# A change to a kernel

A Trainium2 kernel in raw Bass. Each change is traced through the code before it is run; then its result is given, and at the end why.

## The inputs

From the reference program:

~~~python
D_MODEL = 1024
BATCH = 1
SEQ = 512
DEPTH = 1
EPS = 1e-6
CONV_WIDTH = 4
N_BRANCHES = 3
GMLP_WIDTH = D_MODEL
GMLP_GROUPS = 8
GMLP_GROUP_DIM = GMLP_WIDTH // GMLP_GROUPS
GMLP_CHUNK = 128
LRU_WIDTH = D_MODEL
LRU_HEADS = 8
LRU_HEAD_DIM = LRU_WIDTH // LRU_HEADS
LRU_C = 8.0
SSD_WIDTH = D_MODEL
SSD_HEAD_DIM = 64
SSD_HEADS = SSD_WIDTH // SSD_HEAD_DIM
SSD_GROUPS = 4
SSD_HEADS_PER_GROUP = SSD_HEADS // SSD_GROUPS
SSD_STATE = 128
SSD_CHUNK = 128
SSD_CONV_DIM = SSD_WIDTH + 2 * SSD_GROUPS * SSD_STATE
MLP_HIDDEN = 4 * D_MODEL
GMLP_IN = 2 * GMLP_WIDTH
LRU_IN = 2 * LRU_WIDTH
SSD_IN = SSD_WIDTH + SSD_CONV_DIM + SSD_HEADS
GATE_IN = N_BRANCHES * D_MODEL
D_IN = GMLP_IN + LRU_IN + SSD_IN + GATE_IN
SPLIT_POINTS = (GMLP_IN,
                GMLP_IN + LRU_IN,
                GMLP_IN + LRU_IN + SSD_WIDTH,
                GMLP_IN + LRU_IN + SSD_WIDTH + SSD_CONV_DIM,
                GMLP_IN + LRU_IN + SSD_IN)
DEPTH_2 = 2
MEM_LEN = 256
D_FF = 2816
def setup_inputs(seed=0):
    out = dict(first_inputs(seed))
    for name, value in second_inputs(seed + 1).items():
        if name != "x":
            out[name + "_2"] = value
    return out
def setup_inputs(seed=0):
    import zlib
    import numpy as np
    out = dict(_drawn_inputs(seed))
    spreads = {}
    factors = {'lru_b_r': 5.982,
     'lru_b_i': 3.912,
     'ffn1_norm_2': 5.429,
     'mix_norm_2': 3.491,
     'conf_dw_b_2': 6.214,
     'conf_ln_g_2': 36.245,
     'conf_ln_b_2': 36.623,
     'xa_norm_2': 8.0,
     'mem_norm_2': 8.0,
     'ffn2_norm_2': 8.0,
     'final_norm_2': 32.283}
    for name, (base, spread) in spreads.items():
        noise = np.random.default_rng([zlib.crc32(name.encode()), seed]).standard_normal(out[name].shape)
        drawn = base * np.exp(spread * noise) if base else spread * noise
        out[name] = __import__('jax').numpy.asarray(drawn.astype(out[name].dtype))
    for name, factor in factors.items():
        out[name] = (out[name] * factor).astype(out[name].dtype)
    return out
~~~

## The kernel

This version passes the check below. Parts that the changes do not touch are left out, as marked.

~~~python
from contextlib import ExitStack
import numpy as np
import concourse.bass as bass
from concourse import mybir
P = 128
S = 512
D = 1024
KT = D // P
NB = S // P
MEM = 256
EPS = 1e-6
LN_EPS_2 = 1e-5
# ... lines 13 to 19 left out
IDX_SCALE = 0.0625
CONV_TAPS = 31
# ... lines 22 to 37 left out
for _b, _items in enumerate(BATCHES):
    _r = 0
    for _n, _c in _items:
        COL[_n] = _b * P + _r
        _r += _c
    assert _r <= P
SLOTS = [("lru", 0), ("lru", 1)] + [x for _i in range(6) for x in (("ga", _i), ("lru", _i + 2))] + [("ga", 6), ("ga", 7)]
PHASES = [("dt", 1, 8), ("v", 4, 8), ("u", 4, 8)] + [(f"{_n}{_i}", 1, 8) for _n, _i in SLOTS] + [("xbc", 8, 8), ("gb", 8, 8),
          ("z", 4, 8), ("cgate", 4, 8), ("cmix", 4, 8), ("wo", 4, 8)]
for _p in range(4):
    PHASES += [(f"up{_p}", 4, 8), (f"down{_p}", 4, 8)]
# ... lines 49 to 55 stand in the diff
        PHASES += [(f"f2u{_l}{_i}", _n, 8), (f"f2d{_l}{_i}", 4, _n)]
P0, NPAIR, KTS = {}, {}, {}
_at = 0
for _name, _n, _k in PHASES:
    P0[_name], NPAIR[_name], KTS[_name] = _at, _n, _k
# ... lines 61 to 66 stand in the diff
TURN = (6.28125, 0.001934051513671875, 1.2556659146e-06)
def three_dmas(name):
    return name.startswith("kidx")
# ... lines 70 to 80 left out
for _name, _n, _k in PHASES:
# ... lines 82 to 85 left out
for _name, _n, _k in PHASES:
    for _i in range(_n):
# ... lines 88 to 108 left out
        self.sem, self.name, self.n = sem, name, 0
    def mark(self, *key):
        self.n += 1
        Signal.marks[self.name, key] = self.n
        return 1
    def at(self, *key):
        return Signal.marks.get((self.name, key), 1)
def cut(t, i, n=S):
    if isinstance(i, int):
        return t[:, i * n:(i + 1) * n]
    return t[:, bass.ds(i * n, n)]
def build_program(nc, A, out):
    names = [n for n, _, _ in PHASES]
    last_pair = TOTAL - 1
    with ExitStack() as ctx:
        def sb(name, shape, dt=F32):
            return ctx.enter_context(nc.sbuf_tensor(name, shape, dt))
        def sem(name):
            return ctx.enter_context(nc.semaphore(name))
        def signal(name):
            return Signal(sem(name), name)
        raw = sb("raw", [P, 2, KT, 256])
        w_hi = sb("w_hi", [P, 2, KT, P], F32R)
        w_lo = sb("w_lo", [P, 2, KT, P], F32R)
# ... lines 133 to 139 left out
        ident, ones, causal, rot, qcausal = (consts[:, i * P:(i + 1) * P] for i in range(5))
# ... lines 141 to 143 left out
        stat = sb("stat", [P, S])
        rstd = sb("rstd", [P, S])
        small = sb("small", [P, 256])
        size = 37 * S + 8
        arena = sb("arena", [P, size])
        def tmp(i, n=S):
            return temps[:, i * S:i * S + n]
        def at(off, *shape):
            n = int(np.prod(shape))
            assert off + n <= size, (off, shape, size)
            v = arena[:, off:off + n]
            if len(shape) == 1:
                return v
            dims = "abcd"[:len(shape)]
            return v.rearrange(f"p ({' '.join(dims)}) -> p {' '.join(dims)}", **dict(zip(dims[:-1], shape[:-1])))
# ... lines 159 to 162 left out
        G = [ctx.enter_context(nc.psum_tensor(f"G{i}", [P, S], F32)) for i in range(4)]
        B = [ctx.enter_context(nc.psum_tensor(f"B{i}", [P, S], F32)) for i in range(4)] + G
        s_load = [sem("s_load0"), sem("s_load1")]
        s_whi, s_wlo = sem("s_weights_hi"), sem("s_weights_lo")
        s_mm, s_free = sem("s_panels_multiplied"), sem("s_pairs_evacuated")
# ... lines 168 to 173 left out
        full = signal("s_bank_full")
        norm_a, norm_v = signal("s_norm_act"), signal("s_norm_vector")
# ... lines 176 to 183 left out
        rope_v = signal("s_rope")
        conv_v, conv_a, conv_p = signal("s_conv_vector"), signal("s_conv_act"), signal("s_conv_pool")
        dsa_v, dsa_a = signal("s_dsa_vector"), signal("s_dsa_act")
        kv_a = signal("s_memory_keys_act")
        xa_v, xa_a = signal("s_cross_vector"), signal("s_cross_act")
        s_dve, s_act = sem("s_vector_chain"), sem("s_act_chain")
        s_row, s_rows_out = [sem(f"s_head_row{i}") for i in range(2)], sem("s_rows_out")
        loads_free = signal("s_loads_free")
        T = S
# ... lines 193 to 227 left out
        memn = arena[:, 0:8 * MEM]
        sincos = at(4 * T, 2, T)
        mem_in = at(6 * T, 2, D)
        mem_t = arena[:, 10 * T:14 * T]
        ang = [at((14 + i) * T, T) for i in range(5)]
# ... lines 233 to 242 stand in the diff
        cv = [at((35 + k) * T, T) for k in range(2)]
        score, work = at(29 * T, T), at(30 * T, T)
        relus = [at(31 * T, T), at(32 * T, T)]
        bias = [qcausal, tmp(0, 2 * P), at(26 * T + 64, 3 * P), work]
        p_tiles, pt_tiles = [at(x * T, T) for x in (31, 28, 29)], [at(x * T, T) for x in (32, 27)]
        o_tok = rstd
        p_sums, p_inverse = small[:, 16:32], small[:, 32:48]
# ... lines 250 to 256 stand in the diff
        xpt = [at((27 + 2 * i) * T, 2, S) for i in range(2)]
        def source(name, i):
            nk = KTS[name]
            l = int(name[-1]) if name[-1].isdigit() else 0
            def columns(W, c0, r0=0):
                v = W[r0:r0 + nk * P, bass.ds(c0, 256)].rearrange("(k p) n -> p k n", p=P)
                hk = nk // 2
                return [((slice(0, hk), slice(0, 256)), v[:, 0:hk, :]), ((slice(hk, nk), slice(0, 256)), v[:, hk:nk, :])]
# ... lines 265 to 289 left out
            if name[0] == "f":
                layer, part = int(name[3]), int(name[4])
# ... lines 292 to 297 left out
            if n == "kidx":
                v = w2[:, 3072:3136].rearrange("(k p) n -> p k n", p=P)
                w = w2[:, 3136:3140].rearrange("(k p) n -> p k n", p=P)
                return [((slice(0, 8), slice(0, 64)), v), ((slice(0, 8), slice(64, P)), v),
                        ((slice(0, 8), slice(P, P + 4)), w)]
            first = {"conv": 0, "q": 1280, "k": 1792, "vv": 2304, "qidx": 2816}
            if n in first:
                return columns(w2, i * 256 + first[n])
            W, c0 = {"mwo": ("w_out_2", 0), "xk": ("xa_wkv_2", 0), "xv": ("xa_wkv_2", D), "xq": ("xa_wq_2", 0),
                     "xo": ("xa_wo_2", 0)}[n]
            return columns(A[W][l], i * 256 + c0)
# ... lines 309 to 327 stand in the diff
            r = 0
            for n, c in BATCHES[b]:
                v = A[n]
# ... lines 331 to 339 left out
        tap_buffers = [tmp(1), stat[:, :], tmp(4), tmp(5)]
# ... lines 341 to 347 left out
        def normed_for(name):
            return (y_hi, y_lo) if side_of(name) else (xn_hi, xn_lo)
# ... lines 350 to 392 left out
        def ssd_pe(pe, take, turn, panel_of_gb):
            rows_in, rest_in = (0,), (1, 2, 3, 6, 7, 0)
            def row(hh):
                g, r = hh // 4, hh % 4
                bank = take(("row", g, r), (ssd_v, ("seg", g, r)), rows_in)
# ... lines 398 to 400 left out
            for g in range(4):
# ... lines 402 to 407 left out
                bank = take(("cb", g), (ssd_v, ("cb", g)), rest_in)
# ... lines 409 to 415 left out
                for o in range(2):
                    bank = take(("st", g, o), (ssd_v, ("st", g, o)), rest_in)
# ... lines 418 to 421 left out
                for r in range(4):
                    if r % 2 == 0:
                        bank = take(("y", g, r // 2), (ssd_v, ("y", g, r // 2)), rest_in)
# ... lines 425 to 440 left out
        def dsa_pe(pe, l, take, turn, half_kv, rotate, part_of_mixed):
            score_in, turned_in, sums_in, out_in = (2, 3), (6, 7), (0,), ((1,), (0,))
            def scores(s):
                b, hh = steps[s]
                w = (b + 1) * P
                if b == 0:
                    pe.wait_ge(rope_v.sem, rope_v.at("tile", l, "k", hh // 2))
# ... lines 448 to 453 left out
            def sums(step):
                bank = take(("cln", l, step), (conv_v, ("stat", l, step)), sums_in)
                for k in range(2):
                    if step:
                        pe.wait_ge(conv_v.sem, conv_v.at("summand", l, step, k))
                    else:
                        pe.wait_ge(conv_p.sem, conv_p.at("add", l, adds["conf", CONV_TAPS - 1, k]))
                    m = pe.matmul(bank[:, :], ones, cv[k] if step == 0 else tmp(4 + k), start=k == 0, stop=k == 1)
                m.then_inc(full.sem, full.mark("cln", l, step))
            def turn_out(b):
                pe.wait_ge(dsa_v.sem, dsa_v.at("o", l, b))
# ... lines 465 to 474 stand in the diff
                    sums(0)
                if i == square_step:
# ... lines 477 to 479 left out
                if i >= 0:
# ... lines 481 to 483 left out
                    pe.wait_ge(dsa_a.sem, dsa_a.at("pt", l, i))
# ... lines 485 to 490 left out
                if 0 <= i + 1 < len(steps):
                    pe.wait_ge(dsa_a.sem, dsa_a.at("exp", l, i + 1))
# ... lines 493 to 500 left out
        def cross_pe(pe, l, take, turn, half_query, part_of_output):
# ... lines 502 to 504 left out
            def scores(s):
# ... lines 506 to 508 left out
                bank = take(("xs", l, s), (xa_a, ("exp", l, s)), score_in)
# ... lines 510 to 544 left out
        def _(pe):
# ... lines 546 to 554 left out
            def take(key, until, among=None):
                if among:
                    b = among[banks.get(among, 0) % len(among)]
                    banks[among] = banks.get(among, 0) + 1
                else:
                    b = banks["next"] % banks["count"]
                    banks["next"] += 1
                if banks["until"][b] is not None:
                    s_, k_ = banks["until"][b]
                    pe.wait_ge(s_.sem, s_.at(*k_))
                banks["until"][b] = until
                BANK[key] = b
                return B[b]
            def turn(key, blocks, until, among=None):
                bank, m = take(key, until, among), None
                for o, src in enumerate(blocks):
                    m = pe.transpose(bank[0:src.shape[1], o * P:o * P + src.shape[0]], src,
                                     ident[0:src.shape[0], 0:src.shape[0]])
                m.then_inc(full.sem, full.mark(*key))
# ... lines 574 to 599 left out
            def norm_pe(r, n=S):
                bank = take(("norm", r), (norm_v, ("var", r)))
# ... lines 602 to 629 left out
                pe.wait_ge(norm_v.sem, norm_v.at("lo", 0, kt))
# ... lines 631 to 634 left out
            def turn_x(i, k):
# ... lines 636 to 641 left out
                if (i, k) == (2, 1):
                    pe.wait_ge(ssd_v.sem, ssd_v.at("ends"))
                    bank = take(("ends",), (ssd_a, ("ends",)))
# ... lines 645 to 661 left out
            def mix(groups):
                pe.wait_ge(gmlp_v.sem, gmlp_v.at("normed", NB - 1))
                for g in groups:
                    bank = take(("mix", g), (gmlp_v, ("mixed", g)))
# ... lines 666 to 670 left out
            def lru_gates(jj):
                if jj == 0:
                    pe.wait_ge(s_lw, 32)
                pe.wait_ge(lru_v.sem, lru_v.at("conv", jj))
                for g in range(2):
                    bank = take(("ri", jj, g), (lru_a, ("ri", jj, g)))
# ... lines 677 to 681 left out
                     by_tile(gmlp_v, ("lo",), 1) if (name, i) == ("ga", 0) else None,
# ... lines 683 to 687 left out
            def half_kv(l, x):
# ... lines 689 to 695 left out
                hi, lo = normed_for(name)
# ... lines 697 to 704 left out
            def half_query(l, x):
# ... lines 706 to 712 left out
                hi, lo = normed_for(f"xq{l}")
                for kt in range(4 * (x % 2), 4 * (x % 2) + 4):
                    if x < 2:
                        pe.wait_ge(norm_v.sem, norm_v.at("lo", 6 + 5 * l, kt))
# ... lines 717 to 721 left out
            def part_of_mixed(l, k, tiles):
# ... lines 723 to 729 left out
                hi, lo = inner_of(f"mwo{l}")
                for kt in tiles:
                    if kt < 2:
                        pe.wait_ge(conv_v.sem, conv_v.at("lo", l, kt))
# ... lines 734 to 738 left out
            def part_of_output(l, k, tiles):
# ... lines 740 to 743 left out
                hi, lo = inner_of(f"xo{l}")
                for kt in tiles:
                    pe.wait_ge(xa_v.sem, xa_v.at("lo", l, kt))
# ... lines 747 to 751 left out
            def panel_of_gb(p):
# ... lines 753 to 755 left out
                    pe.wait_ge(lru_v.sem, lru_v.at("lo", KT - 1))
# ... lines 757 to 760 left out
                pe.wait_ge(s_wlo, 2 * n + k + 1)
                panel(k, G[k], *(branch if k else normed), tile_order("gb", i), S).then_inc(s_mm, 1)
# ... lines 763 to 765 left out
            def group_sums(g):
                bank = take(("zsum", g), (z_v, ("var", g)))
# ... lines 768 to 776 left out
                gemm(f"up{p}", xn, ready=None if p else by_tile(norm_v, ("lo", 1)), after=None if p else sums_after_first(1))
                gemm(f"down{p}", y, ready=y_ready(BASE[f"down{p}"][2], 8))
            def both_sums(i, k):
                if (i, k) == (0, 0):
                    norm_pe(2)
                    bank = take(("norm", 4), (norm_v, ("var", 4)))
                    pe.wait_ge(norm_v.sem, norm_v.at("summed", 4, KT - 1))
                    pe.matmul(bank[:, :], ones, tmp(4), start=True, stop=True).then_inc(full.sem, full.mark("norm", 4))
# ... lines 785 to 792 left out
            def out_first_half(i, k):
                if (i, k) == (2, 1):
                    pe.wait_ge(norm_a.sem, norm_a.at("gained", 3))
                    for t in range(NB):
                        turn(("out", t, 0), [cut(h_gained, j)[:, t * P:(t + 1) * P] for j in range(4)], (turn_a, ("out", t, 0)))
            def rotate(l, key, among=None):
                kind_, t = key
                pe.wait_ge(s_free, P0[{"qi": "qidx", "ki": "kidx"}.get(kind_, kind_) + str(l)] + t // 2 + 1)
# ... lines 801 to 818 stand in the diff
                    pe.wait_ge(rope_v.sem, rope_v.at("tile", l, "qi", 1))
                    for i in heads:
                        o = 64 * (i % 2)
                        bank = take(("idx", l, b, i), (dsa_a, ("idx", l, b, i)))
                        pe.matmul(bank[:, 0:w], cut(qi, i // 2)[o:o + 64, b * P:(b + 1) * P], ki[o:o + 64, 0:w],
                                  start=True, stop=True).then_inc(full.sem, full.mark("idx", l, b, i))
            for l in range(2):
                def ffn(f, r):
                    for part in range(3):
                        first, last = (f, l, part) == ("f1", 0, 0), (f, l, part) == ("f2", 1, 2)
                        gemm(f"{f}u{l}{part}", normed_for(f"{f}u{l}{part}"), ready=None if part else by_tile(norm_v, ("lo", 2 if first else r)),
                             after=None if part else both_sums if first else sums_after_first(r))
                        gemm(f"{f}d{l}{part}", inner_of(f"{f}d{l}{part}"), ready=y_ready(BASE[f"{f}d{l}{part}"][2], FFN_PARTS[part]),
                             after=memory if first else out_first_half if last else None, unroll=first or last)
                r = 4 + 5 * l
# ... lines 834 to 842 stand in the diff
                    n = P0[f"mwo{l}"] + i
                    pair(f"mwo{l}", i, n, n % 2, inner_of(f"mwo{l}"), inner_of(f"mwo{l}"), S)
                for x in range(4):
# ... lines 846 to 858 left out
            bank = take(("norm", 14), (norm_v, ("var", 14)))
            pe.wait_ge(norm_v.sem, norm_v.at("summed", 14, KT - 1))
# ... lines 861 to 864 left out
            pe.wait_ge(norm_a.sem, norm_a.at("gained", KT - 1))
# ... lines 866 to 870 left out
        def ssd_act(act, link, after_panel_of_gb):
            for g in range(4):
# ... lines 873 to 877 left out
                def exponentials(r):
# ... lines 879 to 884 left out
                    part = slice(64 * (r % 2), 64 * (r % 2) + 64)
# ... lines 886 to 896 left out
        def tap_product(act, l, kind_, t, k):
            if kind_ == "conf":
                src, w, acc = av[k][:, t:t + S], col("conf_dw_2", (l * CONV_TAPS + t) * 2 + k), cv[k]
                act.wait_ge(s_free, P0[f"conv{l}"] + 2)
            else:
                src, w, acc = hc[k][:, t:t + S], col("sc_dw_2", (l * 3 + t) * 2 + k), tmp(2 + k)
# ... lines 903 to 907 left out
            else:
                a = adds[kind_, t, k]
                if a >= 4:
                    act.wait_ge(conv_p.sem, conv_p.at("add", l, a - 4))
                ins = act.activation(tap_buffers[a % 4], src, ACT.Copy, scale=w)
            ins.then_inc(conv_a.sem, conv_a.mark("product", l, kind_, t, k))
        def mem_hi(act, l, j):
            act.activation(cut(normed_for(f"xk{l}")[0], j)[:, 0:MEM], cut(memn, j, MEM), ACT.Copy, scale=col("mem_norm_2", 8 * l + j))\
               .then_inc(norm_a.sem, norm_a.mark("mem_hi", l, j))
        def dsa_act(act, l, prep, product):
# ... lines 918 to 925 stand in the diff
                ins = act.activation(dst, G[k][:, 0:MEM], ACT.Copy)
                if k:
                    ins.then_inc(s_free, 1)
                else:
                    ins.then_inc(kv_a.sem, kv_a.mark("out", l, p))
            for i in range(-2, len(steps)):
                s, p = i + 2, kv_finished(i)
                if s < len(steps):
# ... lines 934 to 936 left out
                    act.activation(att_p(s)[:, 0:w], att_p(s)[:, 0:w], ACT.Exp, scale=-1.0, bias=small[:, s % 4:s % 4 + 1],
                                   accum_out=p_sums[:, c:c + 1]).then_inc(dsa_a.sem, dsa_a.mark("exp", l, s))
# ... lines 939 to 942 left out
                if 0 <= s < len(steps):
                    w = (steps[s][0] + 1) * P
                    act.wait_ge(full.sem, full.at("p", l, s))
                    if s == 1:
                        act.wait_ge(conv_p.sem, conv_p.at("short", l, 1))
                    act.activation(att_pt(s)[:, 0:w], B[BANK.get(("p", l, s), 0)][:, 0:w], ACT.Copy)\
                       .then_inc(dsa_a.sem, dsa_a.mark("pt", l, s))
# ... lines 950 to 956 left out
                if i == short_step:
                    for k in range(2):
                        act.wait_ge(conv_p.sem, conv_p.at("short", l, k))
                        act.activation(cut(mixed_, 2 + k), tmp(2 + k), ACT.Copy).then_inc(conv_a.sem, conv_a.mark("hi", l, 2 + k))
                if i >= 11 and (i - 11) % 8 == 0:
                    out_hi(act, l, (i - 11) // 8)
                if i == root_step:
                    act.wait_ge(conv_v.sem, conv_v.at("stat", l, 1))
                    act.activation(stat[:, :], stat[:, :], ACT.Sqrt).then_inc(conv_a.sem, conv_a.mark("std", l))
# ... lines 966 to 973 left out
                act.activation(cut(mixed_, k), cv[k], ACT.Copy).then_inc(conv_a.sem, conv_a.mark("hi", l, k))
# ... lines 975 to 981 left out
        def cross_act(act, l, prep):
            for i in range(-2, len(cross_steps)):
# ... lines 984 to 1009 left out
                if i >= 0 and cross_steps[i][1] == NB - 1:
                    x = cross_steps[i][0]
                    for d in range(2):
                        act.wait_ge(full.sem, full.at("xo", l, x, d))
                        act.activation(cut(inner_of(f"xo{l}")[0], 2 * x + d), B[BANK.get(("xo", l, x, d), 0)][:, :], ACT.Copy)\
                           .then_inc(xa_a.sem, xa_a.mark("hi", l, 2 * x + d))
        @block.scalar
        def _(act):
# ... lines 1018 to 1021 left out
                act.wait_ge(s_act, chain[0])
            def prep(n, q, landed, k):
                if isinstance(n, int) and n + 1 > last_pair:
# ... lines 1025 to 1031 stand in the diff
                def body(i, n, q, landed):
                    for k in range(2):
                        prep(n, q, landed, k)
                        if k == 0 and (not isinstance(n, int) or n >= 1):
                            act.wait_ge(s_free, n)
                        product(n, k)
                        ins = store(i, k, G[2 * q + k])
# ... lines 1039 to 1059 left out
            def swiglu(name, r=None):
                def body(i, n, q, landed):
                    prep(n, q, landed, 0)
                    if name == "f1u00" and isinstance(i, int) and i == 0:
                        act.wait_ge(norm_v.sem, norm_v.at("var", 4))
                        act.activation(tmp(4), tmp(4), ACT.Sqrt).then_inc(norm_a.sem, norm_a.mark("std", 4))
# ... lines 1066 to 1072 left out
                    act.activation(cut(inner_of(name)[0], i), tmp(2 + q), ACT.Copy).then_inc(s_yh, 1)
# ... lines 1074 to 1083 left out
                act.activation(stat[:, 0:n], stat[:, 0:n], ACT.Sqrt).then_inc(norm_a.sem, norm_a.mark("std", r))
# ... lines 1085 to 1087 left out
                       .then_inc(norm_a.sem, norm_a.mark("hi", r, j))
# ... lines 1089 to 1125 left out
            act.activation(x_sums, x_sums, ACT.Sqrt).then_inc(norm_a.sem, norm_a.mark("std", 0))
            act.wait_ge(norm_v.sem, norm_v.at("rstd", 0))
# ... lines 1128 to 1136 left out
                   .then_inc(norm_a.sem, norm_a.mark("hi", 0, j))
# ... lines 1138 to 1190 left out
                        act.activation(small[:, 0:4], small[:, 0:4], ACT.Sqrt).then_inc(gmlp_a.sem, gmlp_a.mark("std"))
# ... lines 1192 to 1194 left out
                    act.activation(cut(b_hi, g), tmp(4 + g % 2), ACT.Copy).then_inc(gmlp_a.sem, gmlp_a.mark("hi", g))
# ... lines 1196 to 1202 left out
                act.wait_ge(lru_v.sem, lru_v.at("conv", j - 2) if j >= 2 else lru_v.at("pads"))
# ... lines 1204 to 1239 left out
                act.activation(cut(b_hi, j), cut(lru_y, j), ACT.Copy).then_inc(lru_a.sem, lru_a.mark("hi", j))
# ... lines 1241 to 1264 left out
                    act.wait_ge(xbc_v.sem, xbc_v.at("conv", j))
                    if j == 8:
                        act.wait_ge(lru_v.sem, lru_v.at("lo", KT - 1))
# ... lines 1268 to 1290 left out
                act.activation(stat[:, :], stat[:, :], ACT.Sqrt).then_inc(z_a.sem, z_a.mark("std", g))
# ... lines 1292 to 1294 left out
                    act.activation(cut(b_hi, 2 * g + k), tmp(4 + k), ACT.Copy).then_inc(z_a.sem, z_a.mark("hi", 2 * g + k))
# ... lines 1296 to 1349 left out
            def memory(i, k, n):
                if (i, k) == (1, 0):
                    act.wait_ge(turn_v.sem, turn_v.at("mem", 6))
                    act.activation(temps[:, 0:KT * MEM], mem_t, ACT.Square).then_inc(norm_a.sem, norm_a.mark("square", 3))
# ... lines 1354 to 1359 left out
            for l in range(2):
# ... lines 1361 to 1374 left out
                for p, (name, i, k) in enumerate(mix):
# ... lines 1376 to 1382 left out
                    if name in ("qidx", "q", "k"):
                        if k == 0:
                            act.wait_ge(s_free, n)
                        product(n, k)
                        dst = cut(qi if name == "qidx" else qkv, 2 * i + k + (4 if name == "k" else 0))
                        ins = act.activation(dst, G[2 * (n % 2) + k][:, :], ACT.Copy)
                        if k == 1:
                            ins.then_inc(s_free, 1)
# ... lines 1391 to 1401 stand in the diff
                        for x in heads:
                            act.wait_ge(full.sem, full.at("idx", l, b, x))
                            if x >= 2 or b >= 2:
                                act.wait_ge(dsa_v.sem, dsa_v.at("idx", l, *((b, x - 2) if x >= 2 else (b - 1, x + 2))))
                            act.activation(relus[x % 2][:, 0:w], B[BANK.get(("idx", l, b, x), 0)][:, 0:w], ACT.Relu,
                                           scale=IDX_SCALE).then_inc(dsa_a.sem, dsa_a.mark("idx", l, b, x))
# ... lines 1408 to 1421 left out
            act.activation(x_sums, x_sums, ACT.Sqrt).then_inc(norm_a.sem, norm_a.mark("std", 14))
            act.wait_ge(norm_v.sem, norm_v.at("rstd", 14))
# ... lines 1424 to 1427 left out
        def ssd_dve(dve, link, after_panel_of_gb):
            dve.tensor_scalar(half_bias, par[:, COL["b_gate"] + 8:COL["b_gate"] + 16], 0.5, None, ALU.mult)\
               .then_inc(ssd_v.sem, ssd_v.mark("half_bias"))
            dve.wait_ge(xbc_v.sem, xbc_v.at("conv", 15))
# ... lines 1432 to 1511 left out
        def rope(dve, link, l, key, part):
            x = rope_tile(key)
            dve.wait_ge(full.sem, full.at("rot", l, *key))
            dve.tensor_tensor(part, B[BANK.get(("rot", l) + key, 0)][:, :], sincos_r[:, 1, :], ALU.mult)\
               .then_inc(rope_v.sem, rope_v.mark("rot", l, *key))
            link(dve.tensor_tensor(x, x, sincos_r[:, 0, :], ALU.mult))
            dve.tensor_tensor(x, x, part, ALU.add).then_inc(rope_v.sem, rope_v.mark("tile", l, *key))
            dve.wait_ge(rope_v.sem, rope_v.at("tile", l, *key))
# ... lines 1520 to 1541 left out
        def mem_lo(dve, l, j):
            hi, lo = normed_for(f"xk{l}")
# ... lines 1544 to 1547 left out
        def dsa_dve(dve, link, l, lo_of, prep_lo):
            mixed_ = inner_of(f"mwo{l}")
            def mean():
                dve.wait_ge(full.sem, full.at("cln", l, 0))
                dve.tensor_scalar(stat[:, :], B[BANK.get(("cln", l, 0), 0)][:, :], 1.0 / 256, None, ALU.mult)\
                   .then_inc(conv_v.sem, conv_v.mark("stat", l, 0))
                dve.wait_ge(conv_v.sem, conv_v.at("stat", l, 0))
# ... lines 1555 to 1557 left out
            def maximum(s):
# ... lines 1559 to 1563 left out
                if s == 1:
                    dve.wait_ge(conv_p.sem, conv_p.at("short", l, 1))
# ... lines 1566 to 1569 left out
            def out_tok(b):
                c = 8 * (b % 2)
                dve.wait_ge(full.sem, full.at("o", l, b, HEADS2 - 1))
                dve.wait_ge(dsa_a.sem, dsa_a.at("exp", l, 8 * b + HEADS2 - 1))
# ... lines 1574 to 1583 left out
            for i in range(-3, len(steps)):
                if i == square_step + 1:
                    dve.wait_ge(full.sem, full.at("cln", l, 1))
                    dve.tensor_scalar(stat[:, :], B[BANK.get(("cln", l, 1), 0)][:, :], 1.0 / 256, LN_EPS_2, ALU.mult, ALU.add)\
# ... lines 1588 to 1595 stand in the diff
                if p is not None:
                    name, _, k, n = kv_panel(l, p)
                    prep_lo(n, n % 2, k)
                if i in last_selection:
                    select(dve, link, 3, (last_selection[i],))
                if i >= 11 and (i - 11) % 8 == 0:
                    out_lo((i - 11) // 8)
                if i == short_step + 1:
                    for k in range(2):
                        dve.wait_ge(conv_a.sem, conv_a.at("hi", l, 2 + k))
# ... lines 1606 to 1608 left out
                if i == root_step + 1:
                    dve.wait_ge(conv_a.sem, conv_a.at("std", l))
                    link(dve.reciprocal(stat[:, :], stat[:, :]))
                    for k in range(2):
                        dve.tensor_tensor(cv[k], cv[k], stat[:, :], ALU.mult).then_inc(conv_v.sem, conv_v.mark("ln", l, k))
            out_tok(NB - 1)
            out_lo(NB - 1)
            for k in range(2):
                dve.wait_ge(conv_a.sem, conv_a.at("hi", l, k))
                lo_of(cut(mixed_[1], k), cv[k], cut(mixed_[0], k)).then_inc(conv_v.sem, conv_v.mark("lo", l, k))
        def cross_dve(dve, link, l, lo_of, prep_lo, query):
# ... lines 1620 to 1625 left out
            for i in range(-2, len(cross_steps)):
# ... lines 1627 to 1638 left out
                if i >= 0 and cross_steps[i][1] == NB - 1:
                    x = cross_steps[i][0]
                    for d in range(2):
                        dve.wait_ge(xa_a.sem, xa_a.at("hi", l, 2 * x + d))
                        lo_of(cut(inner_of(f"xo{l}")[1], 2 * x + d), B[BANK.get(("xo", l, x, d), 0)][:, :],
                              cut(inner_of(f"xo{l}")[0], 2 * x + d))\
                            .then_inc(xa_v.sem, xa_v.mark("lo", l, 2 * x + d))
        @block.vector
        def _(dve):
# ... lines 1648 to 1652 left out
            def chained(name, body, per_pair, unroll, peel=0, extra=0):
# ... lines 1654 to 1660 left out
                loop_pairs(dve, name, wrapped, unroll=unroll, peel=peel)
                count["n"], count["more"] = base + per_pair * NPAIR[name] + extra, 0
            def prep_lo(n, q, k):
# ... lines 1664 to 1671 stand in the diff
                        prep_lo(n, q, k)
                        if extra:
                            extra(2 * i + k)
                loop_pairs(dve, name, body, unroll=bool(extra) or P0[name] < 2)
            def product(n, k):
                dve.wait_ge(s_mm, 2 * n + (k + 1))
            def lo_of(dst, value, hi):
# ... lines 1679 to 1712 left out
            def norm_tile(r, j, gain=None, g0=0):
                if gain:
                    dve.wait_ge(norm_a.sem, norm_a.at("hi", r, j))
                    hi, lo = norm_buffers(r)
                    dve.scalar_tensor_tensor(cut(lo, j), cut(h, j), col(gain, g0 + j), cut(hi, j).bitcast(F32),
                                             ALU.mult, ALU.subtract).then_inc(norm_v.sem, norm_v.mark("lo", r, j))
# ... lines 1719 to 1728 left out
            def norm_rstd(r, n=S, dst=rstd):
                dve.wait_ge(norm_a.sem, norm_a.at("std", r))
                link(dve.reciprocal(dst[:, 0:n], stat[:, 0:n]))
# ... lines 1732 to 1811 left out
                dve.wait_ge(norm_a.sem, norm_a.at("std", 4))
# ... lines 1813 to 1849 left out
            dve.wait_ge(norm_a.sem, norm_a.at("std", 0))
            dve.reciprocal(x_rstd, x_sums).then_inc(norm_v.sem, norm_v.mark("rstd", 0))
            dve.wait_ge(norm_v.sem, norm_v.at("rstd", 0))
# ... lines 1853 to 1862 left out
                dve.wait_ge(norm_a.sem, norm_a.at("hi", 0, j))
                dve.scalar_tensor_tensor(cut(n_lo, j), B[BANK.get(("xs", j), 0)][:, :], col("norm_mix_g", j),
                                         cut(n_hi, j).bitcast(F32), ALU.mult, ALU.subtract)\
                   .then_inc(norm_v.sem, norm_v.mark("lo", 0, j))
                if j == 4:
                    prep_lo(0, 0, 0)
            z, relu, e, acc, a, b = (x[0:16, :] for x in (dt_z, dt_relu, dt_exp, dt_log, dt_a, dt_b))
# ... lines 1870 to 1920 left out
                dve.wait_ge(gmlp_a.sem, gmlp_a.at("hi", g))
                lo_of(cut(b_lo, g), tmp(4 + g % 2), cut(b_hi, g)).then_inc(gmlp_v.sem, gmlp_v.mark("lo", g))
# ... lines 1923 to 1926 left out
                        dve.wait_ge(gmlp_v.sem, gmlp_v.at("lo", g - 2))
# ... lines 1928 to 1969 left out
                    dve.wait_ge(gmlp_a.sem, gmlp_a.at("std"))
# ... lines 1971 to 1993 left out
                ins.then_inc(lru_v.sem, lru_v.mark("conv", j))
# ... lines 1995 to 2010 left out
                dve.wait_ge(lru_a.sem, lru_a.at("hi", j))
                lo_of(cut(b_lo, j), cut(lru_y, j), cut(b_hi, j)).then_inc(lru_v.sem, lru_v.mark("lo", j))
# ... lines 2013 to 2058 left out
                    ins.then_inc(xbc_v.sem, xbc_v.mark("conv", j))
# ... lines 2060 to 2083 left out
                    dve.wait_ge(z_a.sem, z_a.at("hi", j))
                    lo_of(cut(b_lo, j), tmp(4 + k), cut(b_hi, j)).then_inc(z_v.sem, z_v.mark("lo", j))
# ... lines 2086 to 2166 left out
            for l in range(2):
                def ffn(f, r):
                    for part in range(3):
                        swiglu(f"{f}u{l}{part}", None if part else r)
                        if (f, l, part) == ("f1", 0, 0):
                            dve.wait_ge(norm_v.sem, norm_v.at("xn", 2, KT - 1))
# ... lines 2173 to 2186 left out
                mix = [(name, i, k) for name in MIX for i in range(NPAIR[name + "0"]) for k in range(2)]
                for p, (name, i, k) in enumerate(mix):
                    n = P0[f"{name}{l}"] + i
                    q = n % 2
                    bank = G[2 * q + k][:, :]
                    if p == 0:
# ... lines 2193 to 2207 stand in the diff
                        else:
                            ins = dve.tensor_tensor(dst, bank, rstd[:, :], ALU.mult)
                        if name == "conv" and i == 1:
# ... lines 2211 to 2213 left out
                    if (name, i, k) == ("conv", 1, 1):
# ... lines 2215 to 2218 left out
                    if (name, i, k) == ("conv", 4, 1):
# ... lines 2220 to 2222 left out
                        ins.then_inc(conv_v.sem, conv_v.mark("short_in", l))
                    if p == 3:
                        dve.wait_ge(full.sem, full.at("w_tok", l))
# ... lines 2226 to 2239 stand in the diff
                follow(f"mwo{l}", 1.0, r + 2, "xa_norm_2", 8 * l)
                def query(l, x, k):
                    n = P0[f"xq{l}"] + x
                    if k == 0:
                        dve.wait_ge(s_free, n)
                    product(n, k)
                    ins = dve.tensor_tensor(cut(xq, 2 * x + k), query_bank(l, k)[:, :], rstd[:, :], ALU.mult)
# ... lines 2247 to 2268 left out
            dve.wait_ge(norm_a.sem, norm_a.at("std", 14))
            dve.reciprocal(x_rstd, x_sums).then_inc(norm_v.sem, norm_v.mark("rstd", 14))
            dve.wait_ge(norm_v.sem, norm_v.at("rstd", 14))
# ... lines 2272 to 2280 left out
        def _(pool):
# ... lines 2282 to 2285 left out
            for dst, src in ((g_bc, A["gmlp_ln_g"]), (b_bc, A["gmlp_ln_b"]),
                             (bs_bc, A["gmlp_b_s"].rearrange("o g t -> o (g t)"))):
                pool.dma_start(dst, src.to_broadcast([P, D])).then_inc(s_gb, 16)
# ... lines 2289 to 2301 left out
            pool.wait_ge(s_mm, 2 * P0["up0"] + 2)
            pool.dma_start(mem_in[:, :, :], A["mem_2"][0].rearrange("(t p) d -> p t d", p=P)).then_inc(s_mem, 16)
            pool.dma_start(ang[4].bitcast(I32), A["positions_2"].to_broadcast([P, S])).then_inc(s_pos, 16)
            for l in range(2):
                for (kind_, t, k), a in adds.items():
                    acc = cv[k] if kind_ == "conf" else tmp(2 + k)
# ... lines 2308 to 2314 stand in the diff
                            pool.tensor_tensor(tmp(2 + x), tmp(2 + x), bg[x], ALU.mult)\
                                .then_inc(conv_p.sem, conv_p.mark("short", l, x))
def constants():
    i = np.arange(P)
    ident = np.eye(P, dtype=np.float32)
# ... lines 2320 to 2353 left out
~~~

## The check

Each version is built for the chip and then run in the instruction-level simulator with its race detector on. The run must end, and the outputs must be finite and agree with the reference within bounds. A version can fail by a data race, a semaphore race, a deadlock, NaN or inf, wrong values, a read of memory that it has not written, or a refusal by the build. The simulator fills memory that was never written with NaN and refuses most reads of bytes that still belong to an earlier tile. The race detector takes semaphore waits and drains, with what follows from them, as order. Queue order serves between TensorE's matmuls and transposes, except in the row-tile case below; on another engine it does not order a compute instruction's write after an earlier compute instruction's read, whatever the distance. It also counts as data races, when nothing orders them, two engines on one PSUM bank and 32-partition quadrant, reads included; two matmuls from different row tiles of one tiling mode into one bank and quadrant; and two Pool instructions in which different Q7 cores both read or both write the same 16 partitions, the cores being counted from each operand's start partition. A wait on an engine's compute instruction covers its earlier compute instructions. Most reads of SBUF or PSUM bytes last written under another tensor's name are refused, padding included.

## Change 1, to the kernel above

~~~diff
--- before.py
+++ after.py
@@ -49,7 +49,7 @@
 for _l in range(2):
     for _i, _n in enumerate(FFN_PARTS):
         PHASES += [(f"f1u{_l}{_i}", _n, 8), (f"f1d{_l}{_i}", 4, _n)]
-    PHASES += [(f"kidx{_l}", 1, 8), (f"qidx{_l}", 1, 8), (f"conv{_l}", 5, 8), (f"vv{_l}", 2, 8), (f"q{_l}", 2, 8), (f"k{_l}", 2, 8),
+    PHASES += [(f"kidx{_l}", 1, 8), (f"qidx{_l}", 1, 8), (f"conv{_l}", 5, 8), (f"q{_l}", 2, 8), (f"k{_l}", 2, 8), (f"vv{_l}", 2, 8),
                (f"xk{_l}", 4, 8), (f"xv{_l}", 4, 8),
                (f"mwo{_l}", 4, 8), (f"xq{_l}", 4, 8), (f"xo{_l}", 4, 8)]
     for _i, _n in enumerate(FFN_PARTS):
@@ -61,6 +61,7 @@
     _at += _n
 TOTAL = _at
 COL["both_gains"] = 112
+BY_TOKEN = [P0[f"{_n}{_l}"] + _i for _n in ("vv",) for _l in range(2) for _i in range(NPAIR[f"{_n}{_l}"])]
 BANK = {}
 ROUND = 12582912.0
 PI = 3.1415925
@@ -233,10 +234,10 @@
         qkv = arena[:, 6 * T:14 * T]
         qi = arena[:, 14 * T:16 * T]
         ki = arena[:, 16 * T:17 * T]
-        vt2 = arena[:, 17 * T:21 * T]
         wi = arena[:, 21 * T:22 * T]
-        v_key = [at(x * T, 512) for x in (14, 15, 16, 21)]
+        v_key = [at(x * T, 512) for x in (18, 19, 20, 21)]
         w_tok = small[:, 128:144].rearrange("p (t h) -> p t h", h=4)
+        rstd_tok = small[:, 240:244]
         av = [at(22 * T + k * (S + 30), S + 30) for k in range(2)]
         hc = [at(24 * T + 60 + k * (S + 2), S + 2) for k in range(2)]
         bg = [at((27 + k) * T, T) for k in range(2)]
@@ -250,7 +251,7 @@
         sincos_r = at(33 * T, 2, T)
         mem_rstd = at(20 * T, MEM)
         xq = arena[:, 6 * T:14 * T]
-        xk = arena[:, 17 * T:21 * T]
+        xk = arena[:, 14 * T:18 * T]
         xvt = arena[:, 22 * T:26 * T]
         xv = at(33 * T, 2, D)
         xp = [at(26 * T + i * MEM, MEM) for i in range(2)]
@@ -309,19 +310,24 @@
         def v_out(t):
             return arena[:, (2 * t) * T:(2 * t + 2) * T]
         steps = [(b, hh) for b in range(NB) for hh in range(HEADS2)]
-        MIX = ("kidx", "qidx", "conv", "vv", "q", "k")
+        MIX = ("kidx", "qidx", "conv", "q", "k", "vv")
         first_panel = {x: 2 * (P0[x + "0"] - P0["kidx0"]) for x in MIX}
-        rotations = {4: ("ki", 0), 5: ("qi", 0), 6: ("qi", 1)}
-        rotations |= {first_panel["q"] + 2 + t: ("q", t) for t in range(4)} | {first_panel["k"] + 2 + t: ("k", t) for t in range(2)}
-        late_rotations = {-2: ("k", 2), 0: ("k", 3)}
-        value_turns = {first_panel["q"] + 1 + b: b for b in range(NB)}
-        index_heads = {p + i: (b, (2 * i, 2 * i + 1)) for b, p in ((1, 7), (2, 12), (3, 17)) for i in range(2)}
-        selections = {8 + i: (1, range(4 * i, 4 * i + 4)) for i in range(4)}
-        selections |= {p: (2, range(*r)) for p, r in {13: (0, 2), 14: (2, 5), 15: (5, 8), 16: (8, 11), 18: (11, 13), 19: (13, 16)}.items()}
+        rotations = {2: [("ki", 0)], 4: [("qi", 0), ("qi", 1)]}
+        rotations |= {first_panel["q"] + 2 + t: [("q", t)] for t in range(4)} | {first_panel["k"] + 2 + t: [("k", t)] for t in range(4)}
+        index_heads = {p + i: (b, (2 * i, 2 * i + 1)) for b, p in ((1, 5), (2, 10), (3, 16)) for i in range(2)}
+        selections = {p: (1, range(*r)) for p, r in {6: (0, 1), 7: (1, 3), 8: (3, 7), 9: (7, 11), 10: (11, 15), 11: (15, 16)}.items()}
+        selections |= {p: (2, range(*r)) for p, r in {12: (0, 3), 13: (3, 4), 14: (4, 7), 15: (7, 10)}.items()}
+        selections |= {p: (2, range(p - 8, p - 7)) for p in range(18, 24)}
+        selections |= {24: (3, range(0, 2)), 25: (3, range(2, 4))}
         mean_step, square_step, root_step = 20, 23, 25
         short_step = 2
         kv_pause = (19, 20)
-        last_selection = {i: n for n, i in enumerate((-2, -1, 1, 2, 3, 4, 5, 7, 8, 9, 11, 12, 13, 15, 16, 18))}
+        last_selection = {i: n for n, i in enumerate((-3, -1, 1, 5, 6, 7, 9, 11, 13, 15, 17, 19), 4)}
+        def raw_part(n, k):
+            part = raw[:, n % 2, 4 * k:4 * k + 4, :] if n in BY_TOKEN else raw[:, n % 2, :, k * P:(k + 1) * P]
+            return part.rearrange("p a b -> p (a b)") if n in BY_TOKEN else part
+        def weights_part(w, n, k):
+            return w[:, k].rearrange("p a b -> p (a b)") if n in BY_TOKEN else w[:, k]
         def load_x(eng, t):
             eng.dma_start(x_in[:, t, :], A["x"][0, t * P:(t + 1) * P, :]).then_inc(s_x[t], 16)
         def load_params(eng, b):
@@ -465,10 +471,8 @@
                 turn(("ot", l, b), [o_tok[:, t * P:(t + 1) * P] for t in range(4)], (split_v, ("dsa", l, b)), out_in[b % 2])
             obank = None
             for i in range(-3, len(steps)):
-                if i in late_rotations:
-                    rotate(l, late_rotations[i], (0,))
                 if i == -1:
-                    pe.wait_ge(s_free, P0[f"k{l}"] + 2)
+                    pe.wait_ge(s_free, P0[f"vv{l}"] + 2)
                 if i % 2 and i + 3 < len(steps):
                     scores(i + 3)
                 if i == mean_step:
@@ -801,18 +805,36 @@
                 bank = take(("rot", l) + key, (rope_v, ("rot", l) + key), among)
                 pe.matmul(bank[:, :], rot, rope_tile(key), start=True, stop=True)\
                   .then_inc(full.sem, full.mark("rot", l, *key))
+            def values(l):
+                hi, lo = normed_for(f"vv{l}")
+                for i in range(2):
+                    n = P0[f"vv{l}"] + i
+                    pe.wait_ge(s_free, n - 1)
+                    for k in range(2):
+                        pe.wait_ge(s_wlo, 2 * n + k + 1)
+                        for b in range(NB):
+                            bank = G[2 * (n % 2) + b // 2][:, 256 * (b % 2):256 * (b % 2) + 256]
+                            for kt in range(4 * k, 4 * k + 4):
+                                x = slice(kt * S + b * P, kt * S + (b + 1) * P)
+                                w = slice(kt % 4 * 256, kt % 4 * 256 + 256)
+                                for t, (a, c) in enumerate(((hi, w_hi), (hi, w_lo), (lo, w_hi))):
+                                    m = pe.matmul(bank, a[:, x], weights_part(c, n, k)[:, w],
+                                                  start=(kt == 0 and t == 0 and b % 2 == 0), stop=(kt == KT - 1 and t == 2))
+                        m.then_inc(s_mm, 1)
+                        between_panels(l, first_panel["vv"] + 2 * i + k)
             def between_panels(l, p):
                 if p == 0:
                     norm_pe(5 + 5 * l)
                 if p == 2:
                     pe.wait_ge(s_free, P0[f"kidx{l}"] + 1)
                     turn(("w_tok", l), [wi[:, t * P:(t + 1) * P] for t in range(NB)], (rope_v, ("w_tok", l)))
-                if p in rotations:
-                    rotate(l, rotations[p], (1,) if rotations[p] == ("k", 1) else None)
-                if p in value_turns:
-                    b = value_turns[p]
-                    pe.wait_ge(s_free, P0[f"vv{l}"] + 2)
-                    turn(("v_key", l, b), [cut(vt2, t)[:, b * P:(b + 1) * P] for t in range(4)], (dsa_a, ("v_key", l, b)))
+                    bank = take(("rstd_tok", l), (rope_v, ("rstd_tok", l)))
+                    pe.wait_ge(rope_v.sem, rope_v.at("rstd", l))
+                    for t in range(NB):
+                        m = pe.matmul(bank[:, t:t + 1], rstd[:, t * P:(t + 1) * P], ident[:, 0:1], start=True, stop=True)
+                    m.then_inc(full.sem, full.mark("rstd_tok", l))
+                for key in rotations.get(p, ()):
+                    rotate(l, key)
                 if p in index_heads:
                     b, heads = index_heads[p]
                     w = (b + 1) * P
@@ -834,9 +856,10 @@
                 ffn("f1", r)
                 def between(name):
                     return lambda i, k: between_panels(l, first_panel[name] + 2 * i + k)
-                for name in MIX:
+                for name in MIX[:-1]:
                     gemm(f"{name}{l}", normed_for(f"{name}{l}"), unroll=True, after=between(name),
                          ready=by_tile(norm_v, ("lo", r + 1)) if name == "kidx" else None)
+                values(l)
                 dsa_pe(pe, l, take, turn, half_kv, rotate, part_of_mixed)
                 wide(False)
                 for i in range(1, 4):
@@ -918,8 +941,6 @@
             mixed_, _ = inner_of(f"mwo{l}")
             def kv_out(p):
                 name, i, k, n = kv_panel(l, p)
-                if p == 0:
-                    act.wait_ge(full.sem, full.at("v_key", l, NB - 1))
                 if p == 8:
                     act.wait_ge(conv_a.sem, conv_a.at("product", l, *products[-1]))
                 dst = cut(xk if name[1] == "k" else xvt, 2 * i + k, MEM)
@@ -1025,7 +1046,10 @@
                     return
                 act.wait_ge(s_load[1 - q], landed)
                 act.wait_ge(s_mm, 2 * n + (k + 1))
-                act.activation(w_hi[:, k], raw[:, 1 - q, :, k * P:(k + 1) * P], ACT.Copy).then_inc(s_whi, 1)
+                if isinstance(n, int):
+                    act.activation(weights_part(w_hi, n + 1, k), raw_part(n + 1, k), ACT.Copy).then_inc(s_whi, 1)
+                else:
+                    act.activation(w_hi[:, k], raw[:, 1 - q, :, k * P:(k + 1) * P], ACT.Copy).then_inc(s_whi, 1)
             def product(n, k):
                 act.wait_ge(s_mm, 2 * n + (k + 1))
             def evacuate(name, store, unroll=False):
@@ -1391,11 +1415,15 @@
                     if p < 4:
                         for j in (2 * p, 2 * p + 1):
                             mem_hi(act, l, j)
-                    if p in value_turns:
-                        b = value_turns[p]
-                        act.wait_ge(full.sem, full.at("v_key", l, b))
-                        act.activation(v_key[b], B[BANK.get(("v_key", l, b), 0)][:, :], ACT.Copy)\
-                           .then_inc(dsa_a.sem, dsa_a.mark("v_key", l, b))
+                    if name == "vv" and k == 1:
+                        act.wait_ge(s_free, n)
+                        product(n, k)
+                        act.wait_ge(rope_v.sem, rope_v.at("rstd_tok", l))
+                        for b in range(NB):
+                            ins = act.activation(v_key[b][:, i * 256:(i + 1) * 256],
+                                                 G[2 * (n % 2) + b // 2][:, 256 * (b % 2):256 * (b % 2) + 256],
+                                                 ACT.Copy, scale=rstd_tok[:, b:b + 1])
+                        ins.then_inc(s_free, 1)
                     if p in index_heads:
                         b, heads = index_heads[p]
                         w = (b + 1) * P
@@ -1588,8 +1616,6 @@
                        .then_inc(conv_v.sem, conv_v.mark("stat", l, 1))
                 if i + 3 < len(steps):
                     maximum(i + 3)
-                if i in late_rotations:
-                    rope(dve, link, l, late_rotations[i], rstd[:, :])
                 if i >= 8 and i % 8 == 0:
                     out_tok(i // 8 - 1)
                 p = kv_finished(i)
@@ -1664,8 +1690,12 @@
                 if isinstance(n, int) and n + 1 > last_pair:
                     return
                 dve.wait_ge(s_whi, 2 * n + (k + 3))
-                dve.tensor_tensor(w_lo[:, k], raw[:, 1 - q, :, k * P:(k + 1) * P], w_hi[:, k].bitcast(F32), ALU.subtract)\
-                   .then_inc(s_wlo, 1)
+                if isinstance(n, int):
+                    dve.tensor_tensor(weights_part(w_lo, n + 1, k), raw_part(n + 1, k),
+                                      weights_part(w_hi, n + 1, k).bitcast(F32), ALU.subtract).then_inc(s_wlo, 1)
+                else:
+                    dve.tensor_tensor(w_lo[:, k], raw[:, 1 - q, :, k * P:(k + 1) * P], w_hi[:, k].bitcast(F32), ALU.subtract)\
+                       .then_inc(s_wlo, 1)
             def only_prep(name, extra=None):
                 def body(i, n, q, landed):
                     for k in range(2):
@@ -2193,15 +2223,17 @@
                         norm_var(r + 1)
                     prep_lo(n, q, k)
                     if p == 0:
-                        norm_rstd(r + 1)
+                        dve.wait_ge(norm_a.sem, norm_a.at("std", r + 1))
+                        dve.reciprocal(rstd[:, :], stat[:, :]).then_inc(rope_v.sem, rope_v.mark("rstd", l))
+                        dve.wait_ge(rope_v.sem, rope_v.at("rstd", l))
                         for c in range(2):
                             ins = dve.tensor_tensor(sincos_r[:, c, :], sincos[:, c, :], rstd[:, :], ALU.mult)
                         link(ins)
-                    if name in ("kidx", "conv", "vv"):
+                    if name in ("kidx", "conv"):
                         if k == 0:
                             dve.wait_ge(s_free, n)
                         product(n, k)
-                        dst = ((ki, wi)[k] if name == "kidx" else cut(vt2, 2 * i + k) if name == "vv" else
+                        dst = ((ki, wi)[k] if name == "kidx" else
                                (av[k][:, 30:30 + S], tmp(4 + k), bg[k], hc[k][:, 2:2 + S], tmp(2 + k))[i])
                         if (name, k) == ("kidx", 0):
                             ins = dve.tensor_copy(dst, bank)
@@ -2226,14 +2258,17 @@
                         dve.tensor_copy(w_tok[:, :, :],
                                         B[BANK.get(("w_tok", l), 0)][:, :].rearrange("p (t h) -> p t h", t=NB)[:, :, 0:4])\
                            .then_inc(rope_v.sem, rope_v.mark("w_tok", l))
-                        dve.wait_ge(rope_v.sem, rope_v.at("w_tok", l))
+                        dve.wait_ge(full.sem, full.at("rstd_tok", l))
+                        dve.tensor_copy(rstd_tok, B[BANK.get(("rstd_tok", l), 0)][:, 0:NB])\
+                           .then_inc(rope_v.sem, rope_v.mark("rstd_tok", l))
+                        dve.wait_ge(rope_v.sem, rope_v.at("rstd_tok", l))
                     if p < 4:
                         for j in (2 * p, 2 * p + 1):
                             mem_lo(dve, l, j)
                     if p in index_heads:
                         index_scores(dve, link, l, *index_heads[p])
-                    if p in rotations:
-                        rope(dve, link, l, rotations[p], relus[p % 2])
+                    for key in rotations.get(p, ()):
+                        rope(dve, link, l, key, relus[p % 2])
                     if p in selections:
                         select(dve, link, *selections[p])
                 dsa_dve(dve, link, l, lo_of, prep_lo)
@@ -2308,7 +2343,10 @@
                     pool.wait_ge(conv_a.sem, conv_a.at("product", l, kind_, t, k))
                     if t > 1:
                         pool.wait_ge(conv_p.sem, conv_p.at("add", l, adds[kind_, t - 1, k]))
-                    pool.tensor_tensor(acc, acc, tap_buffers[a % 4], ALU.add).then_inc(conv_p.sem, conv_p.mark("add", l, a))
+                    for x in range(2):
+                        part = slice(x * S // 2, (x + 1) * S // 2)
+                        ins = pool.tensor_tensor(acc[:, part], acc[:, part], tap_buffers[a % 4][:, part], ALU.add)
+                    ins.then_inc(conv_p.sem, conv_p.mark("add", l, a))
                     if (kind_, t, k) == ("short", 2, 1):
                         for x in range(2):
                             pool.wait_ge(conv_p.sem, conv_p.at("add", l, adds["short", 2, x]))
~~~

### Trace

1. Hunks in order, facts only.
- PHASES/MIX: `vv` moves behind `k`. Panels become kidx 0-1, qidx 2-3, conv 4-13, q 14-17, k 18-21, vv 22-25.
- `BY_TOKEN` lists the four `vv` pairs.
- Arena: `vt2` goes, `v_key` moves to 18..21T, `xk` to 14..18T, and `rstd_tok` is small[:, 240:244].
- Schedules: `rotations` becomes lists, with new `index_heads`, `selections` and `last_selection`; late rotations and value turns go.
- `raw_part`/`weights_part` give halves of raw and w_hi/w_lo as 4 k-tiles by 256 columns.
- PE: `values(l)` writes G by token, and four matmuls transpose rstd into one bank.
- dsa_pe waits for vv; ACT evacuates vv with a scale; the old v_key waits and copies go.
- ACT and DVE preparation use the new views.
- DVE marks `("rstd", l)` and copies `rstd_tok`; ropes run over key lists with `relus[p % 2]`.
- Pool splits each add into two column halves.

2. Weights view. w_hi[:, k] holds 8*128 = 1024 elements, and `raw[:, n % 2, 4k:4k+4, :]` holds 4*256 = 1024. For kt = 5, k = 1, the slice is 256:512, which is k-tile 5. Preparation for n+1 into half k waits for `s_mm` 2n+k+1, and `values` reads only half k in panel k. The halves match their release counts.

3. PSUM bits in `values`. Could the second token block lose its start? For b = 0, kt = 0, t = 0, start is true and clears the whole 2 KiB bank. b = 1 begins later in columns 256:512 with clear bits and so overwrites. k = 1 accumulates in both. The Trainium skill's PSUM page describes this idiom: first flag only on the first matmul of the bank, other groups in disjoint columns. Output is [128, 256] fp32, and two fill one bank. Closed by `start=(kt == 0 and t == 0 and b % 2 == 0)`.

4. Counting of vv. PE waits `s_free` n-1 before each pair and increments `s_mm` twice per pair. ACT at k = 1 waits `s_free` n, then `s_mm` 2n+2, and increments `s_free` once. There is one increment per pair, as for the others.

5. rstd_tok. lhsT is rstd[:, block], rhs is ident[:, 0:1]; column t receives rstd[0, token], and rstd comes from a ones matmul, so every row is equal. Four starts in one bank write separate columns and accumulate nothing. PE waits `rope_v.at("rstd", l)`, set by DVE at p = 0, while PE is at p = 2. DVE at p = 3 copies it, and ACT at p = 23 waits for `("rstd_tok", l)`. Other users of small 240:244 could be in lines left out.

6. Do the bank waits of p = 2 to 4 deadlock? At p = 2 PE takes three banks: w_tok, rstd_tok, rot ki. DVE at p = 2 needs only `full` of rot ki, then at p = 3 frees the first two. PE at p = 4 may wait for w_tok, which DVE supplies without anything from PE beyond panel 3. No cycle.

7. Moved arena areas. v_key[3] overwrites wi at 21T at p = 23; the w_tok turn read it, and ACT's wait for rstd_tok stands behind DVE's wait for `full` w_tok. xk over qi and ki is written after ACT has waited for the last idx matmul. Those are ordered.

8. Selections: b = 1 covers 0..15 over p 6..11; b = 2 covers 0..9 over 12..15 and 10..15 over 18..23; b = 3 covers 0..3, then 4..15 from twelve entries of `last_selection`. All 16 rounds exist. The body of `select` is left out.

9. Pool halves: same partitions and same core mapping with separate columns, increment on the second. Nothing overlaps.

10. relus are used both as rope scratch and as the ReLU destination. Do the uses meet? first_panel["q"] = 14, so rotations give p = 16: q0, 17: q1, 18: q2, 19: q3. index_heads gives p = 16: (3, (0, 1)) and p = 17: (3, (2, 3)). They overlap at 16 and 17. In the earlier schedule idx b = 3 lay at 17, 18 and the q ropes began at 20.

11. DVE at p = 16: `index_scores` for heads 0, 1, marking dsa_v idx (3,0) and (3,1); then `rope(dve, link, l, key, relus[p % 2])` with relus[0]. The rope writes relus[0] and marks `("rot", ...)`, multiplies x by cos, then reads relus[0] in `dve.tensor_tensor(x, x, part, ALU.add)`, marking `("tile", ...)`.

12. ACT at p = 17, x = 2: `act.activation(relus[x % 2][:, 0:w], ...)` writes relus[0], w = 512. Its waits are `full` idx (3,2) and, as x >= 2, `dsa_v` idx (3,0). The second precedes the rope on DVE and does not cover it.

13. Does PE carry the order? PE takes rot q0 (bank i), idx 3,0 (i+1), idx 3,1 (i+2), rot q1 (i+3), idx 3,2 (i+4). With four banks in rotation the last is bank i, whose release is rope_v `("rot", l, "q", 0)`. That orders the write of relus[0] only; the later add and its read follow the mark. The idx matmul otherwise waits for tile `qi` 1, from p = 4. A rotation over more banks would give no closer wait.

14. Other routes: panel 17 needs `s_wlo` from DVE's p = 15 preparation, before the rope. ACT's `s_mm` wait rests on the same panel. The `s_free` counts of q come from ACT. The tile q0 mark is awaited by DVE itself and is not among the printed PE or ACT waits before p = 17. So the add's read of relus[0] and ACT's write of relus[0] have no order. Wrong q values could also follow if ACT wins.

15. The qi ropes at p = 4 share relus[0], but each rope ends with DVE's wait for its tile, and ACT's first ReLU stands behind tile qi 1 through PE. Head 3 writes relus[1] before DVE's p = 17 rope uses it, since DVE reads head 3 first. Only relus[0] between p = 16 and 17 is open, in both layers.

16. Weighing: addressing, accumulation and counting of the new value path close. The unordered pair on relus[0] does not depend on schedule for a detector that follows waits. The forecast is a data race between DVE's q0 rope add and ACT's ReLU for block 3, head 2; lines left out are the remaining doubt.

Verdict before the run: it fails with a data race (chance of passing: 18 in 100).

### Result

The version failed with a data race.

~~~text
RaceCondition: Single-core race (core 0)
WRITE(arena) without proper synchronization with prior op READ(arena) which is DVE instruction #1225, but this WRITE is only synchronized with DVE instructions through #1223.
Prior Instruction I-24668 : DVE TensorTensor wait:S[s_vector_chain]>=302 out=[dt.float32@arena_set+3072:[[18952, 128], [1, 512]]] in=[dt.float32@arena_set+3072:[[18952, 128], [1, 512]], dt.float32@arena_set+15872:[[18952, 128], [1, 512]]] op=AluOpType.add  update:S[s_rope]++1
Current Instruction I-18907 : ACT Activation wait:S[s_dsa_vector]>=9 out=[dt.float32@arena_set+15872:[[18952, 128], [1, 512]]] in=[dt.float32@B2_set:[[512, 128], [1, 512]], 0, 0.0625, 0] func=ActivationFunctionType.Relu  update:S[s_dsa_act]++1
~~~

## Trying a fix

Steps 11 to 14 found this. DVE #1225 is the q0 rope's add; ACT's I-18907 overwrites `relus[0]` (15872 = 31 * 512) synchronized only through #1223. Giving the q and k ropes `rstd`, the former late scratch, also removes the p = 17 reuse of `relus[1]`.

~~~diff
--- before.py
+++ after.py
@@ -2269,5 +2269,5 @@
                         index_scores(dve, link, l, *index_heads[p])
                     for key in rotations.get(p, ()):
-                        rope(dve, link, l, key, relus[p % 2])
+                        rope(dve, link, l, key, rstd[:, :] if key[0] in ("q", "k") else relus[p % 2])
                     if p in selections:
                         select(dve, link, *selections[p])
~~~

The ReLU buffers no longer serve q or k ropes. The last printed uses of `rstd` in the mix are the conv panels, ending at p = 13, and each rope waits for its tile before the next writes. No count changes. `out_tok` likely writes `o_tok`, the same storage, only afterwards. The remaining risk is a left-out reader of `rstd`, or another fault in the new schedules or value path that this race hid. Chance of passing: 72 in 100.

The patched version stopped with an error in the simulator.

~~~text
RuntimeError: I-9228: start=False matmul into G0 outside an open accumulation group in that PSUM bank (none started, already stopped, or the data belongs to another group): missing start=True?
~~~

### A second try, on top of the first

The first race is no longer reported and its cause stands; a fault it hid now shows. In `values`, token blocks b = 0 and 1 share a bank (G0 for even n), and only b = 0 starts. At k = 1, block 0 reaches `kt == KT - 1`, `t == 2` and stops; block 1 then issues kt = 4 with start=False, after the stop. The simulator may already object at block 1's kt = 0; the message cut neither case apart. The change's new interleaving set this off, and step 3 missed it. Each block needs one whole group: start, 24 matmuls, stop, then the next block's start, which clears bits but keeps finished data. The `rstd_tok` columns and `turn` blocks already do so. Moving only the stop would still leave block 1 without its own start.

~~~diff
--- before.py
+++ after.py
@@ -813,13 +813,15 @@
                     for k in range(2):
                         pe.wait_ge(s_wlo, 2 * n + k + 1)
-                        for b in range(NB):
-                            bank = G[2 * (n % 2) + b // 2][:, 256 * (b % 2):256 * (b % 2) + 256]
-                            for kt in range(4 * k, 4 * k + 4):
-                                x = slice(kt * S + b * P, kt * S + (b + 1) * P)
-                                w = slice(kt % 4 * 256, kt % 4 * 256 + 256)
-                                for t, (a, c) in enumerate(((hi, w_hi), (hi, w_lo), (lo, w_hi))):
-                                    m = pe.matmul(bank, a[:, x], weights_part(c, n, k)[:, w],
-                                                  start=(kt == 0 and t == 0 and b % 2 == 0), stop=(kt == KT - 1 and t == 2))
-                        m.then_inc(s_mm, 1)
+                    for b in range(NB):
+                        bank = G[2 * (n % 2) + b // 2][:, 256 * (b % 2):256 * (b % 2) + 256]
+                        for kt in range(KT):
+                            x = slice(kt * S + b * P, kt * S + (b + 1) * P)
+                            w = slice(kt % 4 * 256, kt % 4 * 256 + 256)
+                            for t, (a, c) in enumerate(((hi, w_hi), (hi, w_lo), (lo, w_hi))):
+                                m = pe.matmul(bank, a[:, x], weights_part(c, n, kt // 4)[:, w],
+                                              start=(kt == 0 and t == 0), stop=(kt == KT - 1 and t == 2))
+                            if b == NB - 1 and kt % 4 == 3:
+                                m.then_inc(s_mm, 1)
+                    for k in range(2):
                         between_panels(l, first_panel["vv"] + 2 * i + k)
             def between_panels(l, p):
~~~

Every block now has one unbroken group, and ACT reads only after both increments. `s_mm` still rises twice per pair, each time after the last block's final use of that weight half. Both `s_wlo` waits rest on preparation released by the preceding pair, so no cycle appears. The k rotations merely follow the pair. Risks are value layout in left-out readers, dsa scheduling, and another hidden race. Chance of passing: 73 in 100.

The patched version passed the check.

The pass confirms both patches together; the patched version was not run on a chip. Moving the q and k ropes to `rstd` cures the race. The second patch orders more than needed: PE waits for both halves' `s_wlo` before the pair's first matmul, and no panel work stands between the halves any more. "Each block needs one whole group" is false: the message asks for an open group in the bank, and by its wording `stop` on odd b alone would keep that group open for both blocks.

## Why change 1 failed

The rule comes from the check: between DVE and ACT, semaphore waits and drains, with what follows from them, count as order. Before change 1 the block 3 heads lay at 17 and 18 and the q ropes began at 20. The qi ropes were covered by PE's wait for tile `("qi", 1)`.

The second run showed the simulator's rule for groups: issued as in `values`, on all 128 partitions, a start=False matmul needs a group still open in its PSUM bank, and one block's stop closes it for the neighbour too. On the chip the Trainium skill's PSUM page finds no effect of that flag, so the refused order of matmuls would add correctly there, and the second patch only meets the simulator's rule.

The skill's overview calls unsynchronised concurrent access a real hazard, so on a chip ReLU data could enter the q tile (not run).

The trace in hindsight. The forecast of the first failure was right, by the real cause. Steps 10 to 14 decided it.

Step 3 settled the written-bits but did not ask when the group in the bank stops. Block 0 stops at k = 1 while block 1 still has matmuls to issue, and the race hid that refusal until the second run. Step 16 repeated the gap when it counted the accumulation of the value path as closed.

The panel starts (14, 18, 22), the 16 selection rounds per block, the 1024-element halves and the four-bank spacing recount correctly.

Step 13 took a rotation of four banks although `banks["count"]` is not printed; the message agrees with it. Step 5 left other users of small[:, 240:244] open and step 8 left the body of `select` open; the patched version keeps both, so the check found no fault there.

To carry over. When a schedule table moves, list which panels now share a scratch buffer between two engines, and check that the wait before the overwrite covers the buffer's last read, not merely an earlier mark that frees a PSUM bank. When two accumulations share a bank, trace the stop as well as the start.
